# A change to a kernel

A Trainium2 kernel in raw Bass. Each change is traced through the code before it is run; then its result is given, and at the end why.

## The inputs

From the reference program:

~~~python
D_MODEL = 1024
BATCH = 1
SEQ = 256
DEPTH = 2
REL_BUCKETS = 32
REL_MAX_EXACT = 16
REL_MAX_DIST = 128
ATTN_HEADS = 8
GLA_HEADS = 4
GLA_DK = 64
GLA_DV = 128
GLA_RANK = 16
GLA_TAU = 16.0
GLA_CHUNK = 64
SWA_HEADS = ATTN_HEADS
SWA_KV_HEADS = 2
SWA_DH = 64
SWA_WINDOW = 128
MOBA_HEADS = ATTN_HEADS
MOBA_KV_HEADS = 2
MOBA_DH = 128
MOBA_BLOCK = 256
MOBA_TOPK = 3
MOBA_Q_CHUNK = 32
EPS = 1e-6
A_WIDTH = GLA_HEADS * GLA_DV
B_WIDTH = SWA_HEADS * SWA_DH
C_WIDTH = MOBA_HEADS * MOBA_DH
EVEN_WIDTH = A_WIDTH + B_WIDTH
EVEN_SPLITS = (GLA_HEADS * GLA_DK, GLA_HEADS * GLA_DK, A_WIDTH, GLA_RANK, A_WIDTH,
               B_WIDTH, SWA_KV_HEADS * SWA_DH, SWA_KV_HEADS * SWA_DH, B_WIDTH)
EVEN_COLS = 2832
ODD_SPLITS = (C_WIDTH, MOBA_KV_HEADS * MOBA_DH, MOBA_KV_HEADS * MOBA_DH, C_WIDTH)
ODD_COLS = 2560
N_EVEN = (DEPTH + 1) // 2
N_ODD = DEPTH // 2
PLE_DIM = 256
N_EVEN_2 = (DEPTH + 1) // 2
N_ODD_2 = DEPTH // 2
DA_HEADS = 4
DA_HEAD_DIM = 64
ROPE_THETA = 500000.0
def setup_inputs(seed=0):
    out = dict(first_inputs(seed))
    for name, value in second_inputs(seed + 1).items():
        if name != "x":
            out[name + "_2"] = value
    for name, value in third_inputs(seed + 2).items():
        if name != "x":
            out[name + "_3"] = value
    return out
def setup_inputs(seed=0):
    import zlib
    import numpy as np
    out = dict(_drawn_inputs(seed))
    spreads = {}
    factors = {'c_ln_b_2': 2.748,
     'attn_norm_g_3': 2.7,
     'mla_q_norm_g_3': 8.0,
     'mla_kv_norm_g_3': 8.0,
     'ffn_norm_g_3': 4.087,
     'final_norm_g_3': 2.979}
    for name, (base, spread) in spreads.items():
        noise = np.random.default_rng([zlib.crc32(name.encode()), seed]).standard_normal(out[name].shape)
        drawn = base * np.exp(spread * noise) if base else spread * noise
        out[name] = jnp.asarray(drawn.astype(out[name].dtype))
    for name, factor in factors.items():
        out[name] = (out[name] * factor).astype(out[name].dtype)
    return out
~~~

## The kernel

This version passes the check below. Parts that the changes do not touch are left out, as marked.

~~~python
import concourse.bass as bass
from concourse import mybir
F32 = mybir.dt.float32
F32R = mybir.dt.float32r
I32 = mybir.dt.int32
U32 = mybir.dt.uint32
ALU = mybir.AluOpType
ACT = mybir.ActivationFunctionType
AX_X = mybir.AxisListType.X
ENG = mybir.EngineType
ds = bass.ds
P = 128
D = 1024
KT = D // P
SEQ = 256
NT = SEQ // P
# ... lines 17 to 20 left out
RING = 3
# ... lines 22 to 25 left out
NEXP = 8
TOPK3 = 64
NEG = -1.0e30
SLOTS = 128
# ... lines 30 to 32 left out
TWO = (P, P)
THREE = (P, P, META)
N_IN1, N_OUT, N_ODD, N_IN2, N_CIN, N_IN3 = 11, 4, 10, 12, 8, 10
# ... lines 36 to 42 stand in the diff
SPREAD = 1280
SCR = WORK - D
def layout(*fields):
# ... lines 46 to 50 left out
CONSTS, N_CONST = layout(
    ("ident", P), ("tri", P), ("same", P), ("half", 2), ("tril", P), ("causal", P + SEQ),
    ("causal3", P + META + KEYS3), ("cos16", 48), ("sin16", 48), ("cos32", 96), ("sin32", 96), ("experts", NEXP),
    ("upto", P), ("slots", SLOTS), ("tokens", NT))
# ... lines 55 to 60 left out
class Prog:
    def __init__(self, e, step):
        self.e, self.own = e, step
        self.sent, self.passed = {}, {}
        self.chunk = self.again = 0
    def other_way(self):
        other = Prog(self.e, self.own)
        other.sent, other.passed = dict(self.sent), dict(self.passed)
        other.chunk, other.again = self.chunk, AHEAD + MOE_CHUNKS
        return other
    def tell(self, ins, sem):
        ins.then_inc(sem, 1)
        self.sent[sem.num] = self.sent.get(sem.num, 0) + 1
    def told(self, sem):
        return sem, self.sent[sem.num]
    def next(self, sem, by=1):
        self.passed[sem.num] = self.passed.get(sem.num, 0) + by
        return sem, self.passed[sem.num]
    def step(self, ins):
        self.tell(ins, self.own)
    def join(self):
        self.e.wait_ge(*self.told(self.own))
def last_layer(X):
    return 1 + NEXP + (NEXP if X.again else 0)
class Flow:
    def __init__(self, nc, name):
        def sem(what):
            return nc.alloc_semaphore(f"{name}_{what}")
# ... lines 89 to 92 left out
        self.chosen, self.product, self.part_high, self.part_low = (
            sem("chosen"), sem("product_made"), sem("part_high"), sem("part_low"))
        self.weighted, self.w_turned, self.gates_made, self.spread_made, self.kept = (
# ... lines 96 to 105 stand in the diff
    "expert_stored zero_stored rows_stored0 rows_stored1 scale_spread scaled scored small_made small_out soft spatial_done spatial_loaded "
    "spread squared states summed tokens_stored topped turned units_read var_made var_sq weighed wsn_ready x_first x_last "
    "xs_act xs_dve z_made z_scaled").split()
class Kernel:
    def __init__(self, nc, args, out):
# ... lines 111 to 113 left out
        self.ring = buf("ring", [P, RING, CHUNK])
# ... lines 115 to 119 left out
        self.wide = buf("wide", [P, 2, D])
        self.h = buf("h", [P, NT, D])
# ... lines 122 to 124 left out
        self.mix = buf("mix", [P, NT, D])
# ... lines 126 to 131 left out
        self.small = buf("small", [P, 256])
        self.both_gains = self.small[:, 224:240]
        self.ps = nc.alloc_psum_tensor("ps", [P, 8, 512], F32)
# ... lines 135 to 140 stand in the diff
        self.main = Flow(nc, "chunk")
        self.rows_gathered = [nc.alloc_semaphore(f"rows_gathered{u}") for u in range(2)]
        self.s = {name: nc.alloc_semaphore(name) for name in SIGNALS}
        self.steps = {x: nc.alloc_semaphore(f"{x}_steps") for x in ("act", "dve", "pool")}
    def const(self, name, rows=P):
        at, width = CONSTS[name]
        return self.consts[0:rows, at:at + width]
# ... lines 148 to 152 left out
    def row(self, name):
        at, width = ROWS[name]
        return self.rows[:, at:at + width]
    def area(self, at, *shape):
        n = 1
        for x in shape:
            n *= x
        v = self.work[:, at:at + n]
        names = "abcd"[:len(shape)]
        return v if len(shape) == 1 else v.rearrange(f"p ({' '.join(names)}) -> p {' '.join(names)}",
                                                     **dict(zip(names, shape)))
    def tokens(self, lo, width):
# ... lines 165 to 167 left out
    def mix_tile(self, t, rows):
        return self.mix[0:rows, t, :]
def stream_part(k, flow, first, last, offset):
    sp, stream = k.nc.sync, k.a["stream"]
    def load(n, turn):
        for half in range(2):
            if type(turn) is not int or n >= RING:
                sp.wait_ge(flow.split, turn * (2 * RING) + (2 * (n - RING) + half + 1))
            cols = slice(half * HALF, (half + 1) * HALF)
            sp.dma_start(k.ring[:, n % RING, cols], stream[turn * RING + (n + offset), half, :, :]).then_inc(
# ... lines 178 to 184 left out
        with k.nc.Fori(0, turns, engines=(ENG.SP,)) as r:
# ... lines 186 to 190 left out
def split_high(A, k, flow, c, i=0, halves=(0, 1)):
    slot = c % RING
    for half in halves:
        cols = slice(half * HALF, (half + 1) * HALF)
        A.e.wait_ge(flow.landed[slot][half], i * 16 + (c // RING + 1) * 16)
        if half == 0 and (type(i) is not int or c >= RING):
            A.e.wait_ge(flow.used, i * RING + (c + 1 - RING))
        A.e.copy(k.high[:, slot, cols], k.ring[:, slot, cols]).then_inc(flow.high_made, 1)
def split_low(V, k, flow, c, i=0, halves=(0, 1)):
    slot = c % RING
# ... lines 201 to 205 left out
def wait_split(T, flow, c, i=0):
    T.e.wait_ge(flow.split, i * (2 * RING) + (2 * c + 2))
def weights(k, c, lo, n):
    slot = c % RING
    return k.high[:, slot, lo:lo + n], k.low[:, slot, lo:lo + n]
def times(T, out, x, w, start, stop, **more):
    T.e.matmul(out, x[0], w[0], start=start, stop=False, **more)
    T.e.matmul(out, x[0], w[1], start=False, stop=False, **more)
    return T.e.matmul(out, x[1], w[0], start=False, stop=stop, **more)
def split_high_next(A, k, c, halves=(0, 1)):
    if c < k.n_chunks + A.again:
        split_high(A, k, k.main, c, 0, halves)
def split_low_next(V, k, c, halves=(0, 1)):
# ... lines 219 to 221 left out
    step = 2 if sum(tiles) <= 256 else 1
    return [range(k0, min(k0 + step, k_tiles)) for k0 in range(0, k_tiles, step)]
def turn_pe(T, k, src, tiles, k_tiles, freed="parts_low", at=0):
# ... lines 225 to 242 left out
def turn_act(A, k, tiles, k_tiles, high, gain=None, at=0, k0=0):
# ... lines 244 to 251 left out
def turn_dve(V, k, tiles, k_tiles, dst, gain=None, at=0, k0=0):
# ... lines 253 to 265 left out
def newton(V, k, out, var, scratch, done=None):
# ... lines 267 to 291 left out
        ins = T.e.transpose(k.ps[:, 4 + b, (n * NT + t) * P:(n * NT + t + 1) * P], k.h[:, t, kt * P:(kt + 1) * P],
                            k.const("ident"))
    return ins
def turn_pair(T, k, b, turned="turned"):
    turn_columns(T, k, b, 0)
    T.tell(turn_columns(T, k, b, 1), k.s[turned])
def turn_first(T, k, turned="turned"):
    turn_pair(T, k, 0, turned)
    turn_pair(T, k, 1, turned)
def turn_last(T, k, t, turned="turned"):
    for b in (2, 3):
        ins = turn_columns(T, k, b, t)
# ... lines 304 to 306 left out
    turn_dve(V, k, TWO, 4, k.xT, gain, at=4)
# ... lines 308 to 367 left out
        ins = A.e.activation(k.work[:, SCR + t * 512:SCR + (t + 1) * 512], k.h[:, t, cols], ACT.Square,
                             accum_out=squares_of(k, 0)[:, 2 * half + t:2 * half + t + 1])
# ... lines 370 to 382 left out
def deferred_act(A, k, gain, sem, first, last, twice=False, start=False):
    turn_act(A, k, TWO, 4, k.xT[0], gain, at=4)
    if start:
        split_high(A, k, k.main, A.chunk)
    A.e.wait_ge(sem, A.passed.get(sem.num, 0) + first)
# ... lines 388 to 414 left out
def scale_twice_dve(V, k, ahead=None):
# ... lines 416 to 418 left out
        ins = V.e.tensor_tensor(gained[:, t, :], k.h[:, t, :], k.wide[:, 0, :], ALU.mult)
# ... lines 420 to 437 left out
def load_row_act(A, k, name):
    at = WIDE_ROWS.index(name)
    A.e.dma_start(k.wide[:, 0, :], k.a["wide_rows"][:, at * D:(at + 1) * D].to_broadcast([P, D])).then_inc(
# ... lines 441 to 458 left out
    V.tell(V.e.tensor_scalar(meta_of(k), meta_of(k), r, None, ALU.mult), k.s["normed"])
def meta_pe(T, k):
    T.e.wait_ge(*T.next(k.s["normed"]))
    for kt in range(KT):
        ins = T.e.transpose(k.ps[:, 7, kt * META:(kt + 1) * META], meta_of(k)[:, kt * P:(kt + 1) * P],
                            k.const("ident", META)[:, 0:META])
# ... lines 465 to 477 left out
class Round:
    def __init__(self, k, c0, u0, n, i=0):
        par = n % 2
        self.n, self.i, self.e, self.first, self.last = n, i, n // FG, n % FG == 0, n % FG == FG - 1
# ... lines 482 to 489 left out
    def count(self):
# ... lines 491 to 504 left out
def dense_pe(T, k, u):
    high, low = k.xT
    flow, c0 = k.main, T.chunk
    acts = hidden_of(k)[2]
    sem, parts = k.s["added"], k.s["parts_low"]
# ... lines 510 to 515 left out
    def first():
# ... lines 517 to 555 left out
    T.e.wait_ge(*T.next(k.s["diagonal"]))
    for t in range(NT):
        ins = T.e.matmul(k.ps[:, 6, t * P:(t + 1) * P], k.const("tril")[:, P - 1:P].to_broadcast([P, P]),
                         scale_rows(k)[1][:, t, :], start=True, stop=True)
# ... lines 560 to 578 left out
        T.tell(sums(1, t, 0, c, stop=True), k.s["ffn_made"])
    sums(0, 0, 1, c)
    T.tell(sums(1, 0, 1, c, stop=True), k.s["ffn_made"])
    sums(0, 1, 1, c)
    T.e.wait_ge(*T.next(k.s["ffn_added"], 2))
# ... lines 584 to 589 left out
def skip_split(A, k, flow, c, i=0):
    if type(i) is not int or c < k.n_chunks + A.again:
        split_high(A, k, flow, c, i)
def skip_split_low(V, k, flow, c, i=0):
# ... lines 594 to 596 left out
    flow, c0 = k.main, A.chunk
# ... lines 598 to 625 left out
def dense_dve(V, k, u):
    flow, c0 = k.main, V.chunk
    places, sums, (high, low) = hidden_of(k)
    spread, diagonal = scale_rows(k)
# ... lines 630 to 641 left out
        ins = V.e.tensor_scalar(diagonal[:, t, :], k.const("ident"), scale_of(k)[:, t:t + 1], None, ALU.mult)
# ... lines 643 to 712 left out
def heads_made_first(T, k, jobs, n):
    T.e.wait_ge(k.s["heads_v"], jobs.base["heads_v"] + (n + 1) // 2)
    if n > 1:
        T.e.wait_ge(k.s["heads_a"], jobs.base["heads_a"] + n // 2)
# ... lines 717 to 730 left out
            V.tell(V.e.tensor_copy(*job_copy(k, banks, n, jobs[n])), k.s["heads_v"])
# ... lines 732 to 809 left out
        ins = A.e.activation(L, L, ACT.Exp, bias=nmax[:, s, t:t + 1], accum_out=total[:, s, t:t + 1])
    if a.sink is not None:
        ins = A.e.activation(extra[:, s, :], nmax[:, s, :], ACT.Exp, bias=a.sink(s))
# ... lines 813 to 821 left out
    ins = A.e.copy(k.probT[:, h % 2, 0:3, :].rearrange("p b w -> p (b w)"), k.ps[:, bank, at:at + 3 * P])
    if a.meta:
        ins = A.e.copy(k.probM[0:META, h % 2, :, :].rearrange("p b w -> p (b w)"), a.meta_rows(k))
# ... lines 825 to 838 left out
        ins = V.e.tensor_reduce(nmax[:, s, t:t + 1], a.logits_of(k, s, t), AX_X, ALU.max, negate=True)
# ... lines 840 to 844 left out
        ins = V.e.tensor_scalar(nmax[:, s, :], extra[:, s, :], -1.0, None, ALU.mult)
# ... lines 846 to 861 left out
    ins = V.e.tensor_tensor(a.out(h), got, total[:, h, :].unsqueeze(2).to_broadcast([P, NT, a.dv]), ALU.mult)
# ... lines 863 to 865 left out
        ins = V.e.tensor_tensor(a.out(h), a.out(h), a.gate(h), ALU.mult)
# ... lines 867 to 871 left out
def set_up_act(A, k):
# ... lines 873 to 875 left out
    A.e.dma_start(e.down, a["gla_down"]).then_inc(s["down_loaded"], 16)
# ... lines 877 to 899 left out
        ins = T.e.matmul(k.ps[0:8, 6 + kind, 0:BIAS], k.small[0:33, 192:200], bucket[:, kind, 0:BIAS],
                         start=True, stop=True)
    T.tell(ins, k.s["bias_made"])
def bias_vectors_act(A, k):
    A.e.wait_ge(*A.next(k.s["bias_made"]))
# ... lines 905 to 916 left out
def load_bias_act(A, k, kind):
    A.e.wait_ge(k.s[f"rows_stored{kind}"], 16)
    for t in range(NT):
        src = bass.AP(tensor=k.bias_rows.tensor, offset=kind * 8 * BIAS + 255 - t * P,
                      ap=[[2 * 8 * BIAS - 1, P], [BIAS, 8], [1, (t + 1) * P]])
        A.e.dma_start(bias_of(k)[:, :, t * P:(2 * t + 1) * P], src).then_inc(k.s["bias_loaded"], 16)
def chunk_pe(T, k, m, tiles, after=None, within=None, bank=None):
# ... lines 924 to 944 left out
def evac_act(A, k, dst, m, func=None, at=None, r=None, bank=None):
# ... lines 946 to 949 left out
        ins = A.e.activation(dst[:, :, at:at + CW], got, func or ACT.Copy)
# ... lines 951 to 955 left out
def half_pe(T, k, n, part):
    c, t, bank = T.chunk, n % NT, n % 3
    high, low = k.xT
    if part == 0:
        wait_split(T, k.main, c)
        if n >= 3:
            T.e.wait_ge(*T.next(k.s["added"]))
# ... lines 963 to 965 left out
        ins = times(T, k.ps[:, bank, :], x, weights(k, c, kt * 512, 512), kt == 0, kt == 3)
# ... lines 967 to 972 left out
def half_dve(V, k, n):
    t, cols = n % NT, slice(512 * (n // 2 % 2), 512 * (n // 2 % 2 + 1))
    if t == 0:
        V.e.wait_ge(*V.next(k.s["half_made"]))
# ... lines 977 to 979 left out
    V.tell(V.e.tensor_tensor(k.h[:, t, cols], k.h[:, t, cols], k.ps[:, n % 3, :], ALU.add), k.s["added"])
def last_halves_pe(T, k, router=False):
    added = k.s["added"]
# ... lines 983 to 985 left out
    T.e.wait_ge(added, T.passed[added.num] + 2)
# ... lines 987 to 1047 left out
    def out(self, k, h):
        return k.ps[:, 4 + h % 2, h // 2 * SEQ:(h // 2 + 1) * SEQ]
# ... lines 1050 to 1065 left out
def down_pe(T, k, g):
    T.e.wait_ge(*T.next(k.s["down_split"]))
    for kt in range(KT):
        w = tuple(part[:, kt, :] for part in g.down_parts)
        ins = times(T, k.ps[0:16, 2, 0:SEQ], w, (k.xT[0][:, kt, 0:SEQ], k.xT[1][:, kt, 0:SEQ]), kt == 0, kt == KT - 1)
    T.tell(ins, k.s["down_made"])
def gate_pe(T, k, g):
    T.e.wait_ge(*T.next(k.s["down_ready"]))
    for t in range(NT):
        ins = T.e.matmul(k.ps[:, 3, t * 256:(t + 1) * 256], g.downT[:, t * P:(t + 1) * P], g.up, start=True, stop=True)
# ... lines 1076 to 1085 left out
def gla_scores_pe(T, k, g):
    heads_made(T, k)
    T.e.wait_ge(*T.next(k.s["kd_made"]))
# ... lines 1089 to 1115 left out
def even_pe(T, k):
# ... lines 1117 to 1136 left out
    def after5(t):
        if t == 0:
            T.e.wait_ge(*T.next(k.s["cleared"]))
# ... lines 1140 to 1149 left out
    def after10(t):
        if t == 0:
            T.e.wait_ge(*T.next(k.s["copied"]))
            T.e.wait_ge(k.s["evac"], T.passed[k.s["evac"].num] + 1)
            jobs.pe(T, k, range(2))
        if t == 1:
            heads_made_first(T, k, jobs, 2)
            T.e.wait_ge(*T.next(k.s["bias_loaded"], 32))
# ... lines 1158 to 1162 left out
    turn_pe(T, k, k.mix_tile, TWO, 4, at=1)
# ... lines 1164 to 1177 left out
def even_act(A, k):
# ... lines 1179 to 1182 left out
    evac_act(A, k, g.pr, 0, r=r)
    A.e.wait_ge(*A.next(s["down_made"]))
    A.tell(A.e.copy(g.downT, k.ps[0:16, 2, 0:SEQ]), s["down_ready"])
# ... lines 1186 to 1190 left out
    A.step(A.e.activation(g.t1, g.t1, ACT.Exp, scale=-1.0))
    A.join()
    A.tell(A.e.activation(g.t1, g.t1, ACT.Ln, bias=1.0), s["logged"])
    evac_act(A, k, g.pr, 1, r=r)
# ... lines 1195 to 1197 left out
    evac_act(A, k, g.pr, 2, r=r)
# ... lines 1199 to 1201 left out
    A.e.activation(g.t2, g.b, ACT.Exp, scale=-1.0)
# ... lines 1203 to 1205 left out
    A.tell(A.e.activation(g.t3, g.t3, ACT.Exp), s["ends"])
    evac_act(A, k, g.pr, 3, r=r)
# ... lines 1208 to 1210 left out
    evac_act(A, k, g.pr, 4, ACT.Silu, r=r)
    split_high_next(A, k, 7)
    evac_act(A, k, g.pr, 5, ACT.Silu, r=r)
    split_high_next(A, k, 8)
    evac_act(A, k, g.pr, 6, ACT.Silu, r=r)
    A.e.wait_ge(*A.next(s["gla_made"]))
    for b in range(2):
        ins = A.e.copy(k.mix[:, :, 0:512].rearrange("p t (h u e) -> p t h u e", h=2, u=2)[:, :, :, b, :],
                       k.ps[:, 4 + b, :].rearrange("p (h t e) -> p t h e", h=2, t=NT))
    A.tell(ins, s["copied"])
    split_high_next(A, k, 9)
    evac_act(A, k, g.pr, 7, ACT.Silu, r=r)
# ... lines 1223 to 1225 left out
    evac_act(A, k, g.pr, 8, r=r)
    split_high_next(A, k, 11)
    evac_act(A, k, g.pr, 9, r=r)
    jobs_act(A, k, g.swa_jobs, SWA_BANKS, range(2))
    split_high_next(A, k, 12)
    evac_act(A, k, g.pr, 10, r=r)
    jobs_act(A, k, g.swa_jobs, SWA_BANKS, range(2, 3))
    turn_act(A, k, TWO, 4, k.xT[0], at=1)
# ... lines 1234 to 1244 left out
def even_dve(V, k):
    g, ps, s = Even(k), k.ps, k.s
# ... lines 1247 to 1252 left out
        ins = V.e.scalar_tensor_tensor(g.t2[:, t, :], g.z[:, t, :], scale_of(k)[:, t:t + 1], g.b_up, ALU.mult, ALU.add)
# ... lines 1254 to 1268 left out
    V.e.wait_ge(*V.next(s["ends"]))
    V.tell(V.e.tensor_tensor(g.kd, g.key, g.t3, ALU.mult), s["kd_made"])
# ... lines 1271 to 1273 left out
    V.e.wait_ge(*V.next(s["gla_scored"]))
    V.e.wait_ge(*V.told(s["cleared"]))
    mask = k.const("tri").bitcast(U32).unsqueeze(1).to_broadcast([P, NT, P])
    for h in range(4):
        ins = V.e.copy_predicated(g.attT[:, h], mask, g.out(k, h).rearrange("p (t c) -> p t c", t=NT))
# ... lines 1279 to 1293 left out
    V.e.wait_ge(*V.next(s["copied"]))
# ... lines 1295 to 1302 left out
    V.e.wait_ge(*V.next(s["bias_loaded"], 32))
# ... lines 1304 to 1306 left out
    turn_dve(V, k, TWO, 4, k.xT, at=1)
    V.e.wait_ge(s["evac"], evac + 8)
    V.chunk = 11
# ... lines 1310 to 1335 left out
def odd_pe(T, k):
# ... lines 1337 to 1351 left out
    def after(m, t):
        if t == 0:
            if m == 7:
                T.e.wait_ge(*T.next(k.s["bias_loaded"], 32))
# ... lines 1356 to 1360 left out
        chunk_pe(T, k, m, TWO, lambda t, m=m: after(m, t), lambda m=m: turn_heads(m))
# ... lines 1362 to 1423 left out
def odd_dve(V, k):
# ... lines 1425 to 1433 left out
    V.e.wait_ge(*V.next(k.s["bias_loaded"], 32))
# ... lines 1435 to 1465 left out
def block1_act(A, k):
    deferred_act(A, k, "norm0", k.s["x_first"], 48, 0, start=True)
    A.e.wait_ge(k.s["down_loaded"], 16)
# ... lines 1469 to 1475 left out
def block1_dve(V, k):
# ... lines 1477 to 1481 left out
    V.e.wait_ge(*V.next(k.s["down_high"]))
# ... lines 1483 to 1522 left out
def before_attention_act(A, k):
    A.e.wait_ge(*A.next(k.s["angles_made"]))
# ... lines 1525 to 1594 left out
def mixer_pe(T, k):
# ... lines 1596 to 1614 left out
    def after10(t):
        if t == 1:
            T.e.wait_ge(*T.next(k.s["conv_z"]))
# ... lines 1618 to 1628 left out
    T.e.wait_ge(*T.next(k.s["conv_low"]))
    last_halves_pe(T, k)
def mixer_act(A, k):
# ... lines 1632 to 1660 left out
    A.e.wait_ge(*A.next(k.s["conv_made"]))
# ... lines 1662 to 1666 left out
def mixer_dve(V, k):
# ... lines 1668 to 1677 left out
    V.e.wait_ge(*V.next(k.s["angled"]))
# ... lines 1679 to 1724 left out
    V.e.wait_ge(*V.next(k.s["conv_high"]))
# ... lines 1726 to 1776 left out
def ple_act(A, k, gain, twice=False):
# ... lines 1778 to 1803 left out
    added = A.passed.get(k.s["prod_out"].num, 0)
    A.e.wait_ge(k.s["prod_out"], added + 2)
# ... lines 1806 to 1821 left out
    def out(n):
        cols = slice(n * CW, (n + 1) * CW)
        V.e.wait_ge(k.s["evac"], evac + n + 1)
        if n < 3:
            V.e.wait_ge(*V.next(k.s["prod"]))
        else:
            V.e.wait_ge(k.main.used, c0 + 3)
        V.step(V.e.tensor_tensor(tmp[:, n], k.ps[:, 4 + n, :].rearrange("p (t w) -> p t w", t=NT), gate[:, :, cols],
                                 ALU.mult))
        V.join()
        V.tell(V.e.tensor_tensor(k.h[:, 0:NT, cols], k.h[:, 0:NT, cols], tmp[:, n], ALU.add), k.s["prod_out"])
# ... lines 1833 to 1889 left out
def spatial_act(A, k):
# ... lines 1891 to 1897 left out
    for slot, name in enumerate(("lng", "lnb")):
        at = WIDE_ROWS.index(name)
        A.e.dma_start(k.wide[:, slot, :], k.a["wide_rows"][:, at * D:(at + 1) * D].to_broadcast([P, D])).then_inc(
# ... lines 1901 to 1908 left out
    A.e.wait_ge(*A.next(k.s["centred"]))
# ... lines 1910 to 1929 left out
def spatial_dve(V, k):
    z, wsT, scr, normed_v = spatial_of(k)
    vv = z[:, :, D:2 * D]
# ... lines 1933 to 1940 left out
    V.tell(V.e.tensor_scalar(mu, mu, -1.0 / D, None, ALU.mult), k.s["centred"])
    split_low_next(V, k, c0 + 6)
    V.e.wait_ge(k.s["spatial_loaded"], 64)
    V.e.wait_ge(*V.told(k.s["centred"]))
# ... lines 1945 to 1948 left out
    V.tell(V.e.tensor_scalar(var, var, 1.0 / D, 1e-5, ALU.mult, ALU.add), k.s["var_made"])
    V.step(V.e.tensor_tensor(wsT, wsT, k.const("tril").unsqueeze(1).to_broadcast([P, 8, P]), ALU.mult))
# ... lines 1951 to 1960 left out
    def groups(pair):
        V.e.wait_ge(*V.next(k.s["gated_mm"]))
        V.e.wait_ge(k.s["evac"], evac + 5 + pair)
        for g in (2 * pair, 2 * pair + 1):
            cols = slice(g * P, (g + 1) * P)
# ... lines 1966 to 1971 stand in the diff
    turn_dve(V, k, TWO, 4, k.xT, at=2)
    groups(2)
# ... lines 1974 to 1990 left out
class Route:
    def __init__(self, k):
        at = [MOE]
        def area(*shape):
            v = k.area(at[0], *shape)
            at[0] += shape[0] * (shape[1] if len(shape) == 2 else 1)
            return v
        self.rw, self.lg, self.top = area(KT, 8), area(NT, 8), area(NT, 8)
        self.idx, self.idf = area(NT, 8).bitcast(U32), area(NT, 8)
# ... lines 2000 to 2006 stand in the diff
    xs = Route(k).xs
    A.e.wait_ge(k.s["heads_turned"], A.next(k.s["heads_turned"], 2)[1] - 1)
# ... lines 2009 to 2013 left out
def router_operand_dve(V, k, half):
    xs = Route(k).xs
    V.e.wait_ge(*V.next(k.s["heads_turned"], 2))
# ... lines 2017 to 2021 left out
def route_pe(T, k):
    r, ps, s = Route(k), k.ps, k.s
# ... lines 2024 to 2029 left out
    T.e.wait_ge(s["added"], T.passed[s["added"].num] - 1)
    turn_last(T, k, 0, "heads_turned")
# ... lines 2032 to 2035 left out
    T.e.wait_ge(s["added"], T.passed[s["added"].num])
    turn_last(T, k, 1, "heads_turned")
# ... lines 2038 to 2040 left out
    T.e.wait_ge(*T.next(s["chosen_made"]))
    T.e.matmul(ps[:, 0, 0:16], k.const("upto"), r.chosen.rearrange("p t e -> p (t e)"), start=True, stop=True)
    T.tell(T.e.matmul(ps[:, 0, 8:16], r.ones, r.chosen[:, 0, :], start=False, stop=True, skip_group_check=True),
# ... lines 2044 to 2046 left out
    T.e.wait_ge(*T.next(s["normed"]))
def route_act(A, k):
# ... lines 2049 to 2051 left out
    A.e.wait_ge(s["added"], A.passed[s["added"].num] + 6)
# ... lines 2053 to 2055 left out
    A.e.wait_ge(*A.next(s["added"], 8))
# ... lines 2057 to 2064 left out
    A.e.wait_ge(*A.next(s["diff"]))
    A.tell(A.e.activation(k.small[:, 212:214], k.small[:, 210:212], ACT.Exp), s["expd"])
    A.e.wait_ge(*A.told(s["expd"]))
    A.e.dma_start(k.token_rows.rearrange("(t p) d -> p t d", p=P), k.mix[:, :, :]).then_inc(s["tokens_stored"], 16)
def route_dve(V, k):
# ... lines 2070 to 2096 left out
    V.e.wait_ge(*V.next(s["counted"]))
# ... lines 2098 to 2103 left out
    V.e.wait_ge(*V.next(s["counted"]))
# ... lines 2105 to 2126 left out
class Moe:
    def __init__(self, k):
        self.sel, self.spread = k.area(1024, NT, P), k.spread
        self.weighted = k.area(4096, NEXP * NT, P)
        self.chosen = self.weighted
        self.index = k.small[:, 192:200].bitcast(U32)
        self.gate = k.small[:, 56:64]
        self.outs = k.proj[:, 0:NEXP * D]
        self.slots = k.const("slots")
    def out(self, e):
        return self.outs[:, e * D:(e + 1) * D]
    def ranked(self, rank, t):
        return self.out(NT * rank + t)
    def rows(self, e):
        return self.out(e).rearrange("p (n w) -> p n w", n=KT)
def slot_tokens(k, u):
    return tuple(part[:, :, u * SLOTS:(u + 1) * SLOTS] for part in k.xT)
# ... lines 2144 to 2151 left out
def rows_round(late):
    return 8 if late else 1
def moe_pe(T, k, flow, c0, u0, read=None):
    m, ps, kept = Moe(k), k.ps, (NEXP - 1 if T.again else 0)
    ident = k.const("ident")
    def gather(bank, n):
        for kt in range(4 * n, 4 * n + 4):
            for t in range(NT):
                ins = T.e.matmul(ps[:, bank, (kt % 4) * P:(kt % 4 + 1) * P], k.mix[:, t, kt * P:(kt + 1) * P],
                                 m.sel[:, t, :], start=(t == 0), stop=(t == NT - 1))
        T.tell(ins, flow.product)
    def turn_weighted(n):
        T.e.wait_ge(*T.next(flow.weighted))
# ... lines 2165 to 2177 stand in the diff
            T.e.wait_ge(*T.next(sem, 16))
        for kt in range(4 * n, 4 * n + 4):
            ins = T.e.transpose(ps[:, bank, (kt % 4) * P:(kt % 4 + 1) * P], k.mix[:, e % 2, kt * P:(kt + 1) * P],
                                ident)
        T.tell(ins, flow.product)
    def up(g, j, turned=None):
# ... lines 2184 to 2186 left out
        for n in range(KT // 2):
            if n == 2 and turned is not None:
                turn(turned)
# ... lines 2190 to 2192 left out
    def turn(g):
        T.e.wait_ge(flow.acted, g.count())
# ... lines 2195 to 2197 left out
    def down(g, c, i, last=False):
        wait_split(T, flow, c, i)
        T.e.wait_ge(flow.act_low, g.count())
# ... lines 2201 to 2203 left out
        for f, half in order:
            ins = times(T, ps[:, 2 * (g.e % 2) + half, :], tuple(part[:, f * P:(f + 1) * P] for part in g.parts),
                        weights(k, c, f * D + half * 512, 512), g.first and f == 0, g.last and f == 1,
                        skip_group_check=True)
            if last and (f, half) == (1, 0):
                T.tell(ins, flow.half_down)
        ins.then_inc(flow.used, 1)
    def beside(e, r):
# ... lines 2212 to 2219 stand in the diff
            turn_weighted(r - 2)
    def beside_sums(e, r):
        if r == rows_round(e == 0 and not T.again) and e < NEXP - 1:
# ... lines 2223 to 2225 left out
    def one(g):
        before = Round(k, c0, u0, g.n - 1, g.i)
        if g.first:
# ... lines 2229 to 2232 left out
        up(g, 1)
        if type(g.i) is int:
# ... lines 2235 to 2241 stand in the diff
        T.e.wait_ge(*T.next(flow.chosen))
        gather(2, 0)
# ... lines 2244 to 2252 left out
    expert_rounds(k, c0, u0, ENG.PE, one, lambda e: (e == 0 and not T.again) or e == NEXP - 1)
    T.e.wait_ge(*T.next(flow.spread_made, 2))
    turn(Round(k, c0, u0, NEXP * FG - 1))
    for e in SUMMED:
        for half in range(2):
            T.e.wait_ge(*T.next(flow.part_low))
            for t in range(NT):
                for n, part in enumerate(out_parts(k, e, half)):
                    ins = T.e.matmul(token_sums(k, half, t), m.spread[:, e, t * P:(t + 1) * P], part,
                                     start=(e == SUMMED[0] and n == 0), stop=(e == SUMMED[1] and n == 1))
                if e == SUMMED[1]:
                    T.tell(ins, flow.product)
        if e == SUMMED[0]:
            down(Round(k, c0, u0, NEXP * FG - 1), c0 + MOE_CHUNKS - 1, 0, last=True)
    return more
def moe_act(A, k, flow, c0, u0, read=None):
    m, ps, more = Moe(k), k.ps, None
    def high(u, bank, n):
        A.e.wait_ge(*A.next(flow.product))
# ... lines 2272 to 2275 left out
    def gates(n):
        A.e.wait_ge(*A.next(flow.w_turned))
        if n > SUMMED[0]:
# ... lines 2279 to 2287 left out
    def parts(g):
        A.e.wait_ge(flow.act_turned, g.count())
# ... lines 2290 to 2292 left out
        A.tell(A.e.copy(m.out(e), ps[:, 2 * (e % 2):2 * (e % 2) + 2, :].rearrange("p b w -> p (b w)")), flow.kept)
    def beside(e, r):
# ... lines 2295 to 2302 stand in the diff
            A.e.wait_ge(*A.told(flow.gates_made))
            for half in range(2):
                rows(SUMMED[0], m.rows(SUMMED[0]), half)
    def beside_sums(e, r):
        if r == rows_round(e == 0 and not A.again) and e < NEXP - 1:
            high((e + 1) % 2, 2 - 2 * (e % 2), 0)
    def one(g):
# ... lines 2310 to 2315 left out
        split_high(A, k, flow, c0 + 3 * g.n + 2, g.i)
        silu(g)
# ... lines 2318 to 2325 stand in the diff
        A.e.wait_ge(*A.next(k.s["routed"]))
        more = read()
# ... lines 2328 to 2330 left out
    expert_rounds(k, c0, u0, ENG.Activation, one, lambda e: (e == 0 and not A.again) or e == NEXP - 1)
# ... lines 2332 to 2334 left out
    rows(SUMMED[1], out_sums(k, SUMMED[1]), 0)
    A.e.wait_ge(flow.used, c0 + MOE_CHUNKS)
    rows(SUMMED[1], out_sums(k, SUMMED[1]), 1)
# ... lines 2338 to 2344 stand in the diff
                                    ALU.is_equal, ALU.mult)
        V.tell(ins, flow.weighted)
# ... lines 2347 to 2362 left out
    def ranks():
        r, experts = Route(k), k.const("experts")
        for rank in range(2):
            for t in range(NT):
                V.step(V.e.scalar_tensor_tensor(r.hot[:, NT * rank + t, :], experts, r.idf[:, t, rank:rank + 1],
                                                place[:, t, 0:NEXP], ALU.is_equal, ALU.mult))
        V.join()
        V.step(V.e.tensor_reduce(r.slot, r.hot, AX_X, ALU.add))
        V.join()
        V.step(V.e.tensor_scalar(r.off, r.slot, SLOTS - 0.5, 4096.0, ALU.is_gt, ALU.mult))
        for rank in range(2):
            cols = slice(NT * rank, NT * (rank + 1))
            V.step(V.e.scalar_tensor_tensor(r.row[:, cols], r.idf[:, :, rank], float(SLOTS), r.slot[:, cols], ALU.mult,
                                            ALU.add))
        V.join()
        V.step(V.e.tensor_scalar(r.slot, r.slot, -0.5, 4096.0, ALU.is_lt, ALU.mult))
        V.step(V.e.tensor_tensor(r.row, r.row, r.off, ALU.add))
# ... lines 2380 to 2388 stand in the diff
        gate = (k.small[:, 214:216], k.small[:, 212:214])[rank]
# ... lines 2390 to 2398 stand in the diff
    def parts(g):
        V.e.wait_ge(flow.act_high, g.count())
        V.e.tensor_tensor(g.parts[1], g.turned, g.parts[0].bitcast(F32), ALU.subtract).then_inc(flow.act_low, 1)
    def beside(e, r):
        late = e == 0 and not V.again
# ... lines 2404 to 2411 stand in the diff
        if e == NEXP - 1 and r - 1 in SUMMED:
            weigh(r - 1)
        if e == NEXP - 1 and r - 3 in SUMMED:
            spread(r - 3)
        if e == NEXP - 1 and r == NEXP + 2:
            rows(SUMMED[0], m.rows(SUMMED[0]))
    def beside_sums(e, r):
        if r == rows_round(e == 0 and not V.again) and e < NEXP - 1:
            low((e + 1) % 2, 2 - 2 * (e % 2), 0)
    def one(g):
# ... lines 2422 to 2426 left out
        activate(g)
        if type(g.i) is int:
# ... lines 2429 to 2435 stand in the diff
        V.e.wait_ge(*V.told(k.s["routed"]))
        more = read()
# ... lines 2438 to 2440 left out
    expert_rounds(k, c0, u0, ENG.DVE, one, lambda e: (e == 0 and not V.again) or e == NEXP - 1)
    parts(Round(k, c0, u0, NEXP * FG - 1))
    split_low(V, k, flow, c0 + MOE_CHUNKS + 1)
    rows(SUMMED[1], out_sums(k, SUMMED[1]))
    return more
def moe_add_dve(V, k, turn):
    for half in range(2):
        cols = slice(half * 512, (half + 1) * 512)
        for t in range(NT):
            V.e.wait_ge(k.main.product, turn * MOE_PRODUCTS + MOE_PRODUCTS - 4 + 2 * half + t + 1)
            V.tell(V.e.tensor_tensor(k.h[:, t, cols], k.h[:, t, cols], token_sums(k, half, t), ALU.add),
                   k.main.moe_added)
def overflow(k, engine):
    return k.nc.values_load(Route(k).more[0:1, 0:1], engines=(engine,), min_val=0, max_val=1)
def moe_again_pe(T, k):
    T.e.wait_ge(*T.next(k.main.moe_added, 4))
    ident = k.const("ident")
# ... lines 2458 to 2461 left out
def moe_again_act(A, k):
    A.e.wait_ge(*A.next(k.main.moe_added, 4))
    A.next(k.main.product, 4)
# ... lines 2465 to 2585 left out
JOB_BANKS, INDEX_JOB_BANKS, INDEX_BANKS, MLA_BANKS, DSA_BANKS = (3, 4, 5), (0, 6), (6, 7), (3, 4, 5), (3, 4)
# ... lines 2587 to 2612 left out
def index_act(A, k, b3, heads):
    for h in heads:
        A.e.wait_ge(*A.next(k.s["idx_made"]))
        if h >= 2:
            A.e.wait_ge(*A.next(k.s["idx_added"]))
        A.tell(A.e.activation(b3.relu[h % 2], k.ps[:, INDEX_BANKS[h % 2], 0:sum(b3.keys)], ACT.Relu,
                              scale=64 ** -0.5), k.s["relu_made"])
def index_dve(V, k, b3, heads):
    for h in heads:
        V.e.wait_ge(*V.next(k.s["relu_made"]))
        if h:
            V.e.wait_ge(*V.told(k.s["idx_added"]))
# ... lines 2625 to 2634 left out
def choose_dve(V, k, b3, s):
    at = (0, b3.keys[0])
    if s == 0:
        V.join()
        V.e.wait_ge(*V.told(k.s["idx_added"]))
# ... lines 2640 to 2714 left out
def block3_pe(T, k):
# ... lines 2716 to 2720 left out
    T.e.wait_ge(*T.next(k.s["normed"]))
# ... lines 2722 to 2728 left out
    T.e.wait_ge(*T.next(k.s["index_roped"]))
    T.e.wait_ge(*T.next(k.s["pool_roped"]))
    index = Jobs(T, k, b3.index_jobs, INDEX_JOB_BANKS)
# ... lines 2732 to 2795 left out
def block3_act(A, k):
# ... lines 2797 to 2841 left out
    def step(s):
        exp_act(A, k, mla, s)
        spread_act(A, k, mla, s)
# ... lines 2845 to 2885 left out
    A.e.wait_ge(*A.next(k.s["ffn_added"], 2))
    A.step(square_act(A, k, 0))
    preload(A, k, ACT.Sqrt)
    A.e.wait_ge(*A.next(k.s["ffn_added"], 2))
# ... lines 2890 to 2898 left out
def block3_dve(V, k):
# ... lines 2900 to 2962 left out
    for half in range(2):
# ... lines 2964 to 2966 left out
        V.e.wait_ge(*V.told(k.s["ffn_added"]))
        for t in range(NT):
            V.step(V.e.tensor_tensor(gained[:, t, cols], k.h[:, t, cols], k.wide[:, 0, cols], ALU.mult))
    r = scale_h_dve(V, k)
# ... lines 2971 to 3010 stand in the diff
    gathers_pool(G, k, 0)
    with k.nc.If(more > 0):
        G.e.wait_ge(k.main.moe_added, 4)
        gathers_pool(G, k, 1)
def block3_pool(G, k):
# ... lines 3016 to 3019 left out
    G.e.wait_ge(k.s["experts_left"], 1)
# ... lines 3021 to 3079 left out
        moe_again_dve(over, k)
        after_experts_dve(over, k)
        block3_dve(over, k)
# ... lines 3083 to 3088 stand in the diff
def sync_program(k):
    sp, part = k.nc.sync, k.moe_at + MOE_CHUNKS + AHEAD
    set_up_sync(k)
# ... lines 3092 to 3111 left out
def shape_constants():
# ... lines 3113 to 3120 left out
    put("tokens", i[:, None] + P * np.arange(NT)[None, :])
# ... lines 3122 to 3151 left out
def weight_stream(w):
# ... lines 3153 to 3196 left out
    def third(a, ukv, uq):
        first = np.concatenate([a[:, 256:416], a[:, 2464:2536], np.zeros((D, 24), a.dtype), a[:, 0:256]], axis=1)
# ... lines 3199 to 3266 left out
~~~

## The check

Each version is built for the chip and then run in the instruction-level simulator with its race detector on. The run must end, and the outputs must be finite and agree with the reference within bounds. A version can fail by a data race, a semaphore race, a deadlock, NaN or inf, wrong values, a read of memory that it has not written, or a refusal by the build. The simulator fills memory that was never written with NaN and refuses most reads of bytes that still belong to an earlier tile. The race detector takes semaphore waits and drains, with what follows from them, as order. Queue order serves between TensorE's matmuls and transposes, except in the row-tile case below; on another engine it does not order a compute instruction's write after an earlier compute instruction's read, whatever the distance. It also counts as data races, when nothing orders them, two engines on one PSUM bank and 32-partition quadrant, reads included; two matmuls from different row tiles of one tiling mode into one bank and quadrant; and two Pool instructions in which different Q7 cores both read or both write the same 16 partitions, the cores being counted from each operand's start partition. A wait on an engine's compute instruction covers its earlier compute instructions. Most reads of SBUF or PSUM bytes last written under another tensor's name are refused, padding included.

## Change 1, to the kernel above

~~~diff
--- before.py
+++ after.py
@@ -36,7 +36,7 @@
 FFN_CHUNKS = 3 * FG
 MOE_CHUNKS = NEXP * FFN_CHUNKS
 SUMMED = (NEXP - 2, NEXP - 1)
-MOE_PRODUCTS = 2 + 1 + 2 * (NEXP - 1) + 4
+MOE_PRODUCTS = 2 + 2 * (NEXP - 1) + 4
 WORK = 9216
 SWI = 0
 MOE = 3328
@@ -96,10 +96,10 @@
             sem("weighted"), sem("weighted_turned"), sem("gates_made"), sem("spread_made"), sem("expert_kept"))
         self.moe_added, self.half_down = sem("moe_added"), sem("half_down")
 SIGNALS = (
-    "added all_chosen angled angles_made bias_loaded bias_made centred chosen_made cleared conv_high conv_low "
-    "conv_made conv_z copied counted diagonal diff experts_left down_high down_loaded down_made down_ready down_split ends "
+    "added angled angles_made bias_loaded bias_made centred chosen_made cleared conv_high conv_low "
+    "conv_made conv_z copied counted scattered tokens_back diagonal diff experts_left down_high down_loaded down_made down_ready down_split ends "
     "evac expd exped exps ffn_added ffn_made final_done final_loaded gained gated gated_mm gla_done gla_made "
-    "gla_scored half_made heads_a heads_turned heads_v idx_added idx_made index_roped indices_made kd_made "
+    "gla_scored half_made heads_a heads_turned heads_v idx_added idx_made index_roped kd_made "
     "ke_made kept ki_copied ki_turned kr_copied kr_turned kv_added left line_stored logged masked masked_l "
     "meta_parts meta_turned mixed meta_cleared mla_roped normed ones_set out_stored outed p_loaded params parts_high parts_low "
     "plain pool_roped probs_turned prod prod_out qk_roped ranked rank_rows reduced relu_made root route_made routed router_loaded "
@@ -135,6 +135,7 @@
         self.bias_line = nc.dram_tensor("bias_line", [2, 8 * BIAS], F32).ap()
         self.bias_rows = nc.dram_tensor("bias_rows", [P, 2 * 8 * BIAS], F32).ap()
         self.token_rows = nc.dram_tensor("token_rows", [SEQ, D], F32).ap()
+        self.slot_rows = nc.dram_tensor("slot_rows", [NEXP * SLOTS + 1, D], F32).ap()
         self.expert_rows = nc.dram_tensor("expert_rows", [SUMMED[0] * SLOTS + 1, D], F32).ap()
         self.n_chunks = args["stream"].shape[0]
         self.moe_at = N_IN1 + 2 * N_OUT + N_ODD + N_IN2 + FFN_CHUNKS + 3 * N_OUT + 1 + N_CIN
@@ -1966,6 +1967,7 @@
             ins = V.e.scalar_tensor_tensor(k.mix[:, :, cols], group_out(k, g).rearrange("p (t c) -> p t c", t=NT),
                                            k.col("bs", g), z[:, :, cols], ALU.add, ALU.mult)
         V.tell(ins, k.s["spatial_done"])
+    V.e.wait_ge(k.s["zero_stored"], 16 * (NEXP + 1))
     groups(0)
     groups(1)
     split_low_next(V, k, c0 + 9)
@@ -2000,7 +2002,7 @@
         self.gates, self.place, self.place2, self.chosen = area(NT, 8), area(NT, 9), area(NT, 9), area(NT, 8)
         self.pick, self.most, self.ones = area(NT, 8), area(2), area(P)
         self.hot, self.slot, self.off, self.row = area(2 * NT, 8), area(2 * NT), area(2 * NT), area(2 * NT)
-        self.row_index = area(2 * NT).bitcast(U32)
+        self.row_index, self.slot_index = area(2 * NT).bitcast(U32), area(2 * NT).bitcast(U32)
         self.more = self.most[:, 1:2].bitcast(I32)
         self.xs = k.proj[:, 0:KT * SEQ].rearrange("p (k s) -> p k s", k=KT)
 def router_operand_act(A, k, half):
@@ -2165,13 +2167,6 @@
         for t in range(NT):
             ins = T.e.transpose(ps[:, n % 2, t * P:(t + 1) * P], m.weighted[:, NT * n + t, :], ident)
         T.tell(ins, flow.w_turned)
-    def indices(first):
-        T.e.wait_ge(*T.next(k.s["all_chosen"]))
-        for e in range(first, NEXP):
-            for t in range(NT):
-                ins = T.e.matmul(ps[:, 3, e:e + 1], m.chosen[:, e * NT + t, :], k.const("tokens")[:, t:t + 1],
-                                 start=(t == 0), stop=(t == NT - 1))
-        T.tell(ins, flow.product)
     def turn_rows(e, bank, n):
         if n == 0:
             sem = k.rows_gathered[e % 2]
@@ -2212,8 +2207,6 @@
         late = e == 0 and not T.again
         if r == rows_round(late) + 1 and e < NEXP - 1:
             turn_rows(e + 1, 3 - 2 * (e % 2), 1)
-        if late and r == 1:
-            indices(1)
         if e == NEXP - 1 and r - 2 in SUMMED:
             if r - 2 == SUMMED[0]:
                 T.e.wait_ge(flow.kept, kept + e)
@@ -2235,7 +2228,6 @@
             beside_sums(g.e, g.n % FG)
         down(before, g.down, g.i)
     if T.again:
-        indices(0)
         turn_rows(0, 2, 0)
         turn_rows(0, 3, 1)
     else:
@@ -2295,8 +2287,6 @@
         late = e == 0 and not A.again
         if r == rows_round(late) + 1 and e < NEXP - 1:
             high((e + 1) % 2, 3 - 2 * (e % 2), 1)
-        if late and r == 1:
-            A.next(flow.product)
         if e == NEXP - 1 and r - 2 in SUMMED:
             gates(r - 2)
         if e == NEXP - 1 and r == NEXP + 2:
@@ -2318,8 +2308,6 @@
         if type(g.i) is int:
             beside_sums(g.e, g.n % FG)
         split_high(A, k, flow, c0 + 3 * g.n + 3, g.i)
-    if A.again:
-        A.next(flow.product)
     high(0, 2, 0)
     high(0, 3, 1)
     if read is not None:
@@ -2338,7 +2326,6 @@
     return more
 def moe_dve(V, k, flow, c0, u0, gates, place, read=None):
     m, ps, more = Moe(k), k.ps, None
-    product = MOE_PRODUCTS if V.again else 0
     def weigh(n):
         for t in range(NT):
             ins = V.e.tensor_scalar(m.weighted[:, n * NT + t, :], m.slots, place[:, t, n:n + 1], gates[:, t, n:n + 1],
@@ -2380,9 +2367,11 @@
         V.join()
         V.step(V.e.tensor_tensor(r.row, r.row, r.slot, ALU.add))
         V.join()
-        V.step(V.e.tensor_scalar(r.row, r.row, float(SUMMED[0] * SLOTS), None, ALU.min))
+        V.step(V.e.tensor_scalar(r.off, r.row, float(NEXP * SLOTS), None, ALU.min))
+        V.step(V.e.tensor_scalar(r.slot, r.row, float(SUMMED[0] * SLOTS), None, ALU.min))
         V.join()
-        V.tell(V.e.tensor_copy(r.row_index, r.row), k.s["ranked"])
+        V.step(V.e.tensor_copy(r.slot_index, r.off))
+        V.tell(V.e.tensor_copy(r.row_index, r.slot), k.s["ranked"])
     def add(rank, t):
         if (rank, t) == (0, 0):
             V.e.wait_ge(*V.next(k.s["rank_rows"], 16 * 2 * NT))
@@ -2390,9 +2379,6 @@
         V.step(V.e.scalar_tensor_tensor(k.h[:, t, :], m.ranked(rank, t), gate[:, t:t + 1], k.h[:, t, :], ALU.mult,
                                         ALU.add))
         V.join()
-    def indices(count, first):
-        V.e.wait_ge(flow.product, product + count)
-        V.tell(V.e.tensor_copy(m.index[:, first:NEXP], ps[:, 3, first:NEXP]), k.s["indices_made"])
     def activate(g):
         V.e.wait_ge(flow.silu, g.count())
         V.e.tensor_tensor(g.act, g.hidden[:, 1, :], g.silu, ALU.mult).then_inc(flow.acted, 1)
@@ -2404,8 +2390,6 @@
         if r == rows_round(late) + 1 and e < NEXP - 1:
             low((e + 1) % 2, 3 - 2 * (e % 2), 1)
         if late and r == 1:
-            indices(3, 1)
-        if e == 1 and r == 0:
             ranks()
         if e == NEXP - 1 and 3 <= r < 3 + 2 * NT:
             add(*divmod(r - 3, NT))
@@ -2429,7 +2413,7 @@
             beside_sums(g.e, g.n % FG)
         split_low(V, k, flow, c0 + 3 * g.n + 3, g.i)
     if V.again:
-        indices(1, 0)
+        ranks()
     low(0, 2, 0)
     low(0, 3, 1)
     if read is not None:
@@ -2971,40 +2955,48 @@
     V.e.wait_ge(*V.told(k.s["scaled"]))
     V.tell(V.e.tensor_scalar(k.h[:, 0, :], gained[:, 0, :], r[:, 0:1], None, ALU.mult), k.s["final_done"])
 def gathers_pool(G, k, turn):
-    m, flow, r = Moe(k), k.main, Route(k)
-    place, first = (r.place, r.place2)[turn], 1 - turn
-    for e in range(first, NEXP):
-        for t in range(NT):
-            ins = G.e.tensor_scalar(m.chosen[:, e * NT + t, :], m.slots, place[:, t, e:e + 1], None, ALU.is_equal)
-    G.tell(ins, k.s["all_chosen"])
-    G.e.wait_ge(k.s["tokens_stored"], 16)
-    G.e.wait_ge(*G.next(k.s["indices_made"]))
-    if turn == 0:
-        zero = m.out(NEXP - 1)[0:1, :]
-        G.step(G.e.memset(zero, 0.0))
-        G.join()
-        G.e.dma_start(k.expert_rows[SUMMED[0] * SLOTS:SUMMED[0] * SLOTS + 1, :], zero).then_inc(k.s["zero_stored"], 16)
+    m, flow, r, first = Moe(k), k.main, Route(k), 1 - turn
+    product = turn * MOE_PRODUCTS
     def store(e):
         G.e.wait_ge(flow.kept, turn * (NEXP - 1) + e + 1)
         G.e.dma_start(k.expert_rows[e * SLOTS:(e + 1) * SLOTS, :], m.out(e)).then_inc(k.s["expert_stored"], 16)
+    G.e.wait_ge(k.s["tokens_stored"], 16)
+    if turn:
+        G.e.dma_start(k.mix[:, :, :], k.token_rows.rearrange("(t p) d -> p t d", p=P)).then_inc(k.s["tokens_back"], 16)
+        G.e.wait_ge(k.s["tokens_back"], 16)
+    else:
+        G.e.wait_ge(k.s["normed"], 2)
+    G.e.wait_ge(*G.next(k.s["ranked"]))
+    G.e.wait_ge(k.s["zero_stored"], 16 * (NEXP + 1))
+    for n in range(2 * NT):
+        G.e.indirect_dma_start(k.slot_rows, bass.IndirectOffsetOnAxis(ap=r.slot_index[:, n:n + 1], axis=0),
+                               k.mix[:, n % NT, :], None).then_inc(k.s["scattered"], 16)
+    G.e.wait_ge(k.s["scattered"], (turn + 1) * 16 * 2 * NT)
     for e in range(first, NEXP):
         if e >= 4:
             store(e - 4)
         if e >= first + 2:
-            G.e.wait_ge(flow.product, turn * MOE_PRODUCTS + 3 + 2 * (e - 2))
-        G.e.indirect_dma_start(k.mix[:, e % 2, :], None, k.token_rows,
-                               bass.IndirectOffsetOnAxis(ap=m.index[:, e:e + 1], axis=0)).then_inc(
-                                   k.rows_gathered[e % 2], 16)
+            G.e.wait_ge(flow.product, product + 2 + 2 * (e - 2))
+        elif not turn:
+            G.e.wait_ge(flow.product, 2)
+        G.e.dma_start(k.mix[:, e % 2, :], k.slot_rows[e * SLOTS:(e + 1) * SLOTS, :]).then_inc(k.rows_gathered[e % 2], 16)
     for e in range(NEXP - 4, SUMMED[0]):
         store(e)
-    G.e.wait_ge(*G.next(k.s["ranked"]))
-    G.e.wait_ge(k.s["zero_stored"], 16)
     G.e.wait_ge(k.s["expert_stored"], (turn + 1) * 16 * SUMMED[0])
     for n in range(2 * NT):
         G.e.wait_ge(flow.used, k.moe_at + turn * (AHEAD + MOE_CHUNKS) + 3 * (FG * SUMMED[0] + 3 + 2 * n))
         G.e.indirect_dma_start(m.ranked(*divmod(n, NT)), None, k.expert_rows,
                                bass.IndirectOffsetOnAxis(ap=r.row_index[:, n:n + 1], axis=0)).then_inc(
                                    k.s["rank_rows"], 16)
+def clear_rows_pool(G, k):
+    zero = k.mix[:, 1, :]
+    G.e.wait_ge(k.s["ffn_added"], 1)
+    G.step(G.e.memset(zero, 0.0))
+    G.join()
+    for e in range(NEXP):
+        G.e.dma_start(k.slot_rows[e * SLOTS:(e + 1) * SLOTS, :], zero).then_inc(k.s["zero_stored"], 16)
+    G.e.dma_start(k.expert_rows[SUMMED[0] * SLOTS:SUMMED[0] * SLOTS + 1, :], zero[0:1, :]).then_inc(
+        k.s["zero_stored"], 16)
 def experts_pool(G, k):
     G.e.wait_ge(*G.next(k.s["routed"]))
     more = overflow(k, ENG.Pool)
@@ -3083,6 +3075,7 @@
 def gpsimd_program(k):
     G = Prog(k.nc.gpsimd, k.steps["pool"])
     angles_pool(G, k)
+    clear_rows_pool(G, k)
     experts_pool(G, k)
     block3_pool(G, k)
     G.e.wait_ge(k.s["out_stored"], 32)
~~~

### Trace

1. The diff, hunk by hunk.
   - `MOE_PRODUCTS` loses its `1`: 21 becomes 20.
   - `SIGNALS` drops `all_chosen` and `indices_made`, and adds `scattered` and `tokens_back`.
   - A DRAM tensor `slot_rows` [1025, 1024] is added.
   - `spatial_dve` waits `zero_stored` at 144 before `groups(0)`, which writes `k.mix`.
   - `Route` gains four columns, `slot_index`.
   - `moe_pe` loses `indices` (PSUM bank 3, one `flow.product`) and its two calls.
   - `moe_act` loses two skips of `flow.product`.
   - `moe_dve` loses `product` and `indices`. `ranks()` makes two index tensors and moves to expert 0, round 1, or to the start of the second turn.
   - `gathers_pool` now scatters `k.mix` to `slot_rows`, then loads plain rows.
   - `clear_rows_pool` zeroes `mix[:, 1, :]` and stores it nine times. `gpsimd_program` calls it after `angles_pool`.

2. Product counts. In turn 0, the PE tells `flow.product` twice in the initial gathers (`gather(2, 0)` is printed, its companion is left out, and ACT consumes `high(0, 2, 0)` and `high(0, 3, 1)`). Then `turn_rows` gives 2 each for experts 1 to 7, or 14, and the sums give 4. The total is 20. In turn 1 there are 8 experts times 2, or 16, plus 4: again 20. The old totals were 2+1+14+4 and 1+16+4, both 21. `moe_add_dve` waits at 20-4+1 for its first sum, which is product 17, the first sum. ACT's two skips go along with the removed increments. The constant agrees.

3. Does a row load overwrite a `mix` half that the PE still reads? Turn 0 has `first` = 1. For e=1 and e=2 the waits are at product 2, when both gathers have read all of `mix`. For e=3 the wait is 2+2*(3-2) = 4, when both `turn_rows(1)` products are done, and `mix[:, 1]` is free. For e=7 it is 12, after `turn_rows(5)`. In turn 1, e=0 and 1 follow the wait on `scattered`, e=2 waits 20+2 (both products of expert 0), and e=7 waits 32. Each reuse follows its reader by a count. PE matmuls complete in program order, so a count covers the earlier ones.

4. The index arithmetic. `r.row` is expert*128 + slot, plus 4096 where the slot is out of range. `r.off` is its minimum with 1024, and `r.slot` its minimum with 768. Were `r.off` and `r.slot` still being read? Their last readers, the two additions into `r.row`, each precede a `V.join()`. After a further join come the two copies to `slot_index` and `row_index`; `ranked` sits on the later one, and a wait on it covers the earlier. Expert 0 slot 0 gives 0; expert 7 slot 127 gives 1023; out of range gives 1024, the last of 1025 rows. No offset leaves the tensor. For n = 0..3, `slot_index[:, n]` holds rank n//2, token tile n%2, and the source is `k.mix[:, n % NT, :]`: the tiles match.

5. Is `ranks()` too early for its inputs? `idf` and `place` come from `route_dve`, and the DVE waits on its own `routed` before `read()`, ahead of expert 0's rounds. In turn 1 the rewriting of `row_index` follows `add`'s wait for `rank_rows` 64, which also ends Pool's earlier reads of `slot_index`, because Pool waited for `scattered` before that. Ordered on both turns.

6. Unfilled rows. A plain load takes all 128 rows of an expert. Without a clear, the unfilled ones would be NaN. The eight stores cover rows 0 to 1023, and the ninth covers `expert_rows` row 768; Pool waits 16*(8+1) = 144 before scattering. Row 1024 is not cleared, but loads end at row 1023, so it is never read. In turn 1, unfilled rows hold finite old data, and no index or spread selector picks them. No NaN enters.

7. Completion semaphores. Nine clears share `zero_stored`, four scatters share `scattered`; the waits are at 144 and 64 (128 in turn 1), the full sums. The Trainium skill's DMA page says an intermediate value does not show which bytes landed and the full count does. These waits take the full counts, so no partial fill can meet them.

8. Is `mix[:, 1, :]` free during the clear? The memset waits `ffn_added` at 1. Dense FFN follows the mixer, whose use of `mix` ends in the transposes feeding the residual. `G.join()` orders the memset before the stores. The next printed writer is `groups(0)`, behind the 144 wait. Whether `spatial_of` or a left-out dense line borrows `mix` is not visible. `angles_pool` precedes `before_attention_act`'s wait for `angles_made`, so Pool is free by then. The DVE waits Pool, Pool waits only an earlier DVE tell: no cycle.

9. The wait `k.s["normed"], 2` in turn 0. One tell of `normed` and the call of the printed meta tell stand on left-out lines; `route_pe` takes a `normed` at its end. A count below 2 would stop Pool, but no printed line shows that count short. This stays open. The data dependency itself is also covered by `tokens_stored`.

10. Could Pool wait for something behind its own loads? `ranked` comes at expert 0, round 1. `rows_round(late)` is 8, so the PE asks for expert 1's rows later than that. In turn 1, `ranks()` precedes `low(0, 2, 0)`, while `turn_rows(0, 2, 0)` waits for Pool, which waits only for `ranked` and DMAs. No cycle forms.

11. Do the four scatters in flight race on `slot_rows`? Within range, expert and slot are unique for each chosen token, so the rows are disjoint. Overflowed tokens share row 1024. The DMA page warns that a repeated destination index keeps one writer's data; since that row is unread, values are safe. But several scatters writing it with no wait between them are unordered. This needs more than 128 tokens on one expert, against an average of 512/8 = 64. A detector that took each indirect write as covering the whole tensor would also object; the lines do not settle its footprint.

12. The second turn's reload of `mix` from `token_rows` follows `moe_added` 4, after every transpose of `mix`, and `tokens_back` 16 precedes the scatter. `slot_index` adds 16 bytes to areas starting at column 3328, with well under 768 columns before `weighted` at 4096: no overlap.

13. Forecast: counts, indices, clears and buffer reuse all close. The riskiest new access is the four concurrent scatters into `slot_rows`, ordered after the clear by the wait at 144 and before the loads by the wait on `scattered`, and disjoint by unique slots unless an expert overflows. The literal `normed` count is the second risk. A pass is expected, with a data race as the likeliest failure.

Verdict before the run: it passes the check (chance of passing: 66 in 100).

### Result

The version passed the check.

## Why change 1 passed

A near version failed with a data race:

~~~text
RaceCondition: Single-core race (core 0)
WRITE(mix) without proper synchronization with prior op READ(mix) that updates tokens_stored to 16, but this WRITE only waited on tokens_stored >= 0. Both are SDMA packets (numbered per (queue, engine) ring, over the whole run, in the order their producers registered them): prior is packets on HWDGE queue of Activation (qActDynamicHW) engines 0,1,2,3,4,5,6,7,8,9,10,11,12,13,14,15 (#25 on engine 0); current is packets on SWDGE queue 0 (qPoolDynamic) engines 0,1,2,3,4,5,6,7,8,9,10,11,12,13,14,15 (#7 on engine 0): different DMA queues, and nothing but a waited semaphore orders packets across queu [cut]
[cut]
~~~

From that version to this one:

~~~diff
--- before.py
+++ after.py
@@ -1216,5 +1216,4 @@
     evac_act(A, k, g.pr, 6, ACT.Silu, r=r)
     A.e.wait_ge(*A.next(s["gla_made"]))
-    A.e.wait_ge(s["zero_stored"], 48)
     for b in range(2):
         ins = A.e.copy(k.mix[:, :, 0:512].rearrange("p t (h u e) -> p t h u e", h=2, u=2)[:, :, :, b, :],
@@ -1969,4 +1968,5 @@
                                            k.col("bs", g), z[:, :, cols], ALU.add, ALU.mult)
         V.tell(ins, k.s["spatial_done"])
+    V.e.wait_ge(k.s["zero_stored"], 16 * (NEXP + 1))
     groups(0)
     groups(1)
@@ -2961,6 +2961,6 @@
         G.e.wait_ge(flow.kept, turn * (NEXP - 1) + e + 1)
         G.e.dma_start(k.expert_rows[e * SLOTS:(e + 1) * SLOTS, :], m.out(e)).then_inc(k.s["expert_stored"], 16)
+    G.e.wait_ge(k.s["tokens_stored"], 16)
     if turn:
-        G.e.wait_ge(k.s["tokens_stored"], 16)
         G.e.dma_start(k.mix[:, :, :], k.token_rows.rearrange("(t p) d -> p t d", p=P)).then_inc(k.s["tokens_back"], 16)
         G.e.wait_ge(k.s["tokens_back"], 16)
@@ -2968,5 +2968,5 @@
         G.e.wait_ge(k.s["normed"], 2)
     G.e.wait_ge(*G.next(k.s["ranked"]))
-    G.e.wait_ge(k.s["zero_stored"], 48)
+    G.e.wait_ge(k.s["zero_stored"], 16 * (NEXP + 1))
     for n in range(2 * NT):
         G.e.indirect_dma_start(k.slot_rows, bass.IndirectOffsetOnAxis(ap=r.slot_index[:, n:n + 1], axis=0),
@@ -2991,7 +2991,8 @@
 def clear_rows_pool(G, k):
     zero = k.mix[:, 1, :]
+    G.e.wait_ge(k.s["ffn_added"], 1)
     G.step(G.e.memset(zero, 0.0))
     G.join()
-    for e in SUMMED:
+    for e in range(NEXP):
         G.e.dma_start(k.slot_rows[e * SLOTS:(e + 1) * SLOTS, :], zero).then_inc(k.s["zero_stored"], 16)
     G.e.dma_start(k.expert_rows[SUMMED[0] * SLOTS:SUMMED[0] * SLOTS + 1, :], zero[0:1, :]).then_inc(
~~~

The easiest break is the first row load of turn 0, `G.e.dma_start(k.mix[:, e % 2, :], ...)`. It overwrites `mix`, whose contents at that point have three kinds of earlier reader:
- the PE gathers, closed by `G.e.wait_ge(flow.product, 2)`;
- the four scatters, closed by the wait on `scattered` at 64;
- the Activation-queue store of `k.mix` to `k.token_rows`, which raises `tokens_stored`.

In the near version the wait on `tokens_stored` stood inside `if turn:`, so turn 0 never took it. The waits on `normed`, `ranked`, `zero_stored`, `scattered` and `product` did not cover that store's completion. The message names this pair of queues: a READ(mix) on qActDynamicHW and a WRITE(mix) on qPoolDynamic that "only waited on tokens_stored >= 0". The write is likely the first load, for expert 1. Here `G.e.wait_ge(k.s["tokens_stored"], 16)` precedes the branch and covers both turns.

The rule stands in the message and in the skill's DMA page: different queues are not ordered, and only the full completion count shows that a DMA has finished. The counts also hold: 20 products per turn, 144 for nine clears, and 64, then 128, for the scatters.

On a chip. No chip run of this version is shown, and a pass in the simulator leaves that open.

The trace in hindsight. The pass rests on steps 2 to 7 and 12. Step 3 checks the `mix` reuse but names only PE readers in turn 0. The Activation store that raced in the near version is missing, and step 9 mentions `tokens_stored` only as a data dependency. Step 13 then names the scatters as the riskiest access.

Step 10 is false in "waits only for `ranked` and DMAs": Pool also takes `G.e.wait_ge(k.main.moe_added, 4)` before turn 1. That is a DVE tell, which step 12 itself cites; no deadlock was reported, but whether the second turn ran is not shown.

Step 8 (other uses of `mix`) and step 9 (`normed` at 2) rested on left-out lines; the run met no fault there. In step 11 no race on row 1024 was reported, but whether an expert overflowed is not shown.

To carry over. When a DMA starts to overwrite a buffer, list every earlier reader, including stores issued on another engine's queue. Check that in every branch that reaches the write, waits or drains, with what follows from them, cover each engine's reads and each store issued on another queue.
